# A change to a kernel

A Trainium2 kernel in raw Bass. Each change is traced through the code before it is run; then its result is given, and at the end why.

## The inputs

From the reference program:

~~~python
D_MODEL = 1024
BATCH = 1
SEQ = 512
DEPTH = 1
GRID_W = 64
HEAD_DIM = 64
ATTN_HEADS = 8
ATTN_KV_HEADS = 2
ATTN_GROUP = ATTN_HEADS // ATTN_KV_HEADS
ROPE_THETA = 10000.0
Q_BLOCK = 128
HGRN_HEADS = 8
HGRN_KEY_DIM = 64
HGRN_VAL_DIM = 64
HGRN_CHUNK = 32
ATTN_WIDTH = ATTN_HEADS * HEAD_DIM
KV_WIDTH = ATTN_KV_HEADS * HEAD_DIM
HGRN_KW = HGRN_HEADS * HGRN_KEY_DIM
HGRN_VW = HGRN_HEADS * HGRN_VAL_DIM
D_FF = 2816
NORM_EPS = 1e-6
IN_SPLITS = (ATTN_WIDTH, KV_WIDTH, KV_WIDTH, HGRN_KW, HGRN_KW, HGRN_KW, HGRN_VW, HGRN_VW, D_MODEL, D_MODEL)
IN_WIDTH = 3 * KV_WIDTH + ATTN_WIDTH - KV_WIDTH + 3 * HGRN_KW + 2 * HGRN_VW + 2 * D_MODEL
kernel_name = "hybrid_gqa_axial_hgrn2_macaron"
_drawn_inputs = setup_inputs
def setup_inputs(seed: int = 0) -> dict:
    key = jax.random.key(seed)
    ks = jax.random.split(key, 20)
    f32 = jnp.float32
    def w(k, shape, fan_in):
        return jax.random.normal(k, shape, f32) * (fan_in ** -0.5)
    def gain(k, shape):
        return 1.0 + 0.02 * jax.random.normal(k, shape, f32)
    return {
        "x": jax.random.normal(ks[0], (BATCH, SEQ, D_MODEL), f32),
        "ffn1_norm_g": gain(ks[1], (DEPTH, D_MODEL)),
        "ffn1_w_gate": w(ks[2], (DEPTH, D_MODEL, D_FF), D_MODEL),
        "ffn1_w_up": w(ks[3], (DEPTH, D_MODEL, D_FF), D_MODEL),
        "ffn1_w_down": w(ks[4], (DEPTH, D_FF, D_MODEL), D_FF),
        "mix_norm_g": gain(ks[5], (DEPTH, D_MODEL)),
        "w_in": w(ks[6], (DEPTH, D_MODEL, IN_WIDTH), D_MODEL),
        "q_norm_g": gain(ks[7], (DEPTH, HEAD_DIM)),
        "k_norm_g": gain(ks[8], (DEPTH, HEAD_DIM)),
        "hgrn_lb_logits": 0.1 * jax.random.normal(ks[9], (2, DEPTH + 1, HGRN_KW), f32),
        "hgrn_out_norm_g": gain(ks[10], (DEPTH, HGRN_VW)),
        "w_branch_attn": w(ks[11], (DEPTH, ATTN_WIDTH, D_MODEL), ATTN_WIDTH),
        "w_branch_hgrn": w(ks[12], (DEPTH, HGRN_VW, D_MODEL), HGRN_VW),
        "w_out": w(ks[13], (DEPTH, D_MODEL, D_MODEL), D_MODEL),
        "ffn2_norm_g": gain(ks[14], (DEPTH, D_MODEL)),
        "ffn2_w_gate": w(ks[15], (DEPTH, D_MODEL, D_FF), D_MODEL),
        "ffn2_w_up": w(ks[16], (DEPTH, D_MODEL, D_FF), D_MODEL),
        "ffn2_w_down": w(ks[17], (DEPTH, D_FF, D_MODEL), D_FF),
        "final_norm_g": gain(ks[18], (D_MODEL,)),
    }
def setup_inputs(seed=0):
    import zlib
    import numpy as np
    out = dict(_drawn_inputs(seed))
    spreads = {}
    factors = {'ffn1_norm_g': 5.869,
     'mix_norm_g': 5.759,
     'q_norm_g': 8.0,
     'k_norm_g': 8.0,
     'hgrn_lb_logits': 8.0,
     'hgrn_out_norm_g': 8.0,
     'ffn2_norm_g': 7.548,
     'final_norm_g': 2.91}
    for name, (base, spread) in spreads.items():
        noise = np.random.default_rng([zlib.crc32(name.encode()), seed]).standard_normal(out[name].shape)
        drawn = base * np.exp(spread * noise) if base else spread * noise
        out[name] = __import__('jax').numpy.asarray(drawn.astype(out[name].dtype))
    for name, factor in factors.items():
        out[name] = (out[name] * factor).astype(out[name].dtype)
    return out
~~~

## The kernel

This version passes the check below. Parts that the changes do not touch are left out, as marked.

~~~python
from contextlib import ExitStack
import numpy as np
import concourse.bass as bass
from concourse import mybir
F32 = mybir.dt.float32
F32R = mybir.dt.float32r
I32 = mybir.dt.int32
U32 = mybir.dt.uint32
ALU = mybir.AluOpType
ACT = mybir.ActivationFunctionType
AX = mybir.AxisListType
P = 128
D, S, FF = 1024, 512, 2816
HD = 64
NH, NKV = 8, 2
HH = 8
CHUNK = 32
NCH = S // CHUNK
EPS = 1e-6
KT = D // P
FT = FF // P
ST = S // P
UW = KT * P
DW = FT // 2 * P
RAW_SLOTS, W_SLOTS, AHEAD = 2, 4, 3
PAIRS = HH // 2
LINE = 256
STREAMS = [("up1", 2 * FT, UW), ("down1", 2 * KT, DW), ("proj", 26, UW), ("gates", 2 * KT, UW),
           ("branch", KT, UW),
           ("wout", KT, UW), ("up2", 2 * FT, UW), ("down2", 2 * KT, DW)]
BASE, WIDTH = {}, []
for _name, _count, _width in STREAMS:
    BASE[_name] = len(WIDTH)
    WIDTH += [_width] * _count
UNITS = len(WIDTH)
PROJ = ([("av", 0), ("ak", 0)] + [("aq", t) for t in range(4)] + [("hi", t) for t in range(4)]
        + [("hf", h) for h in range(4)] + [("hq", t) for t in range(4)]
        + [("hf", h) for h in range(4, HH)] + [("hg", t) for t in range(4)])
V_TILES = {i: w for w, i in enumerate(i for i, (kind, _) in enumerate(PROJ) if kind in ("av", "hi"))}
FIRST_ITEM = 9
GATES_ATTN, GATES_SILU, GATES_TILE = [0, 1], [2, 3], [[4], [5], [6], [7], [8], [9, 10], [11], [12, 13]]
GATE_PLACES = ([("x", n) for n in range(6)] + [("hq", 0), ("spare", 0), ("hgate", 0), ("hq", 1), ("hq", 2), ("hgate", 1),
               ("hq", 3), ("hgate", 2), ("k_in0", 0), ("k_in1", 0)])
GATES_LAST = [14, 15]
TILES = 2 * PAIRS
SCRATCH = 2048
ITEMS = 4 * ST
MIX_CONSTS = [("cos", S), ("sin", S), ("keep", S), ("mask", 2 * P), ("head_mean", P), ("swap", P)]
MIX_COLS = sum(w for _, w in MIX_CONSTS)
def build(nc, xT_in, up1, down1, proj, gates, branch, wout, up2, down2, mix_const, small_const, gains, lb_logits, x_spill, outT):
    with ExitStack() as ctx:
        def sb(name, shape, dt=F32):
            return ctx.enter_context(nc.sbuf_tensor(name, shape, dt))
        def sem(name):
            return ctx.enter_context(nc.semaphore(name))
        small = sb("small", [P, 2 * P])
        ones, ident = small[:, 0:P], small[:, P:2 * P]
        norm_v, norm_y, norm_t = (sb(n, [P, ST]) for n in ("norm_v", "norm_y", "norm_t"))
        gain = sb("gain", [P, 42])
        gq8 = sb("gq8", [P, 1])
        lbl = sb("lbl", [P, 2, HH])
        lb, one_minus_lb, lb_minus_one = (sb(n, [P, HH]) for n in ("lb", "one_minus_lb", "lb_minus_one"))
        lbt = sb("lbt", [P, 2, HH])
        neg_max, prob_sum = sb("neg_max", [P, ITEMS, 2]), sb("prob_sum", [P, ITEMS, 2])
        inv_sum = sb("inv_sum", [P, ITEMS, 2])
        pad_at = -(-nc.sbuf_base // 32) * 32
        big_at = -(-(pad_at + 32) // LINE) * LINE
        sb("to_line", [P, (big_at - pad_at) // 4])
        xT = sb("xT", [P, KT, S])
        h_hi, h_lo = sb("h_hi", [P, KT, S], F32R), sb("h_lo", [P, KT, S], F32R)
        raw = sb("raw", [P, RAW_SLOTS, DW])
        w_hi, w_lo = sb("w_hi", [P, W_SLOTS, DW], F32R), sb("w_lo", [P, W_SLOTS, DW], F32R)
        rs = sb("rs", [P, S])
        sq_sum = sb("sq_sum", [P, S])
        sq = sb("sq", [P, S])
        REGION = 110 * 1024
# ... lines 77 to 80 left out
        def at(name, kib, shape, dt=F32):
            n = 4 * int(np.prod(shape[1:]))
            assert kib * 1024 + n <= REGION, name
            return nc.alloc_sbuf_tensor_at(name, shape, dt, offset=region_at + int(kib * 1024))
        assert ffn_words * 4 <= 88 * 1024
        g_hi, g_lo = at("g_hi", 0, [P, FT, S], F32R), at("g_lo", 44, [P, FT, S], F32R)
        gn, sg, un = at("gn", 88, [P, S]), at("sg", 90, [P, S]), at("un", 92, [P, S])
        forget = at("forget", 0, [P, HH, S])
        yb = at("yb", 0, [P, 2 * PAIRS, S], F32R)
        ya_hi, ya_lo = at("ya_hi", 16, [P, 4, S], F32R), at("ya_lo", 24, [P, 4, S], F32R)
        hq, hgate = at("hq", 32, [P, 4, S]), at("hgate", 40, [P, 4, S])
        v_h = at("v_h", 48, [P, ST, S])
        consts = at("consts", 56, [P, MIX_COLS])
        c = {}
        col = 0
        for name, width in MIX_CONSTS:
            c[name] = consts[:, col:col + width]
            col += width
        qk = at("qk", 64, [P, 5, S])
        v_a = at("v_a", 74, [P, ST, P])
        prob = at("prob", 76, [P, 2, S])
        prob_t = at("prob_t", 80, [P, 2, ST, P])
        q_cos = prob
        v_tmp = at("v_tmp", 85, [P, S])
        q_sq, q_ms, q_rs, q_t = (at(n, 87 + 2 * i, [P, S]) for i, n in enumerate(("q_sq", "q_ms", "q_rs", "q_t")))
        silu_tmp = [q_sq, q_ms, q_rs, q_t]
        k_in = [at("k_in0", 64, [P, S]), sq_sum]
        b_cum = [at("b_cum0", 66, [P, S]), at("b_cum1", 68, [P, S]), at("b_cum2", 78, [P, S])]
        k_sc = [at("k_sc0", 70, [P, S]), at("k_sc1", 72, [P, S])]
        q_sc, k_end = at("q_sc", 74, [P, S]), at("k_end", 76, [P, S])
        k_nat = sq
        v_exp = [at("v_exp0", 88, [P, ST, HD, 4]), at("v_exp1", 80, [P, ST, HD, 4])]
        state = at("state", 84, [P, HD, NCH])
        sc_m = [at("sc_m0", 96, [P, 2, S]), at("sc_m1", 100, [P, 2, S])]
        decay = [at("decay0", 104, [P, 2, S])[:].rearrange("p a b -> p (a b)"),
                 xT[:, 6:8, :].rearrange("p a b -> p (a b)")]
        spare = at("spare", 108, [P, 1, S])
        o_ms, o_rs = at("o_ms", 92, [P, S]), at("o_rs", 94, [P, S])
        o_t = at("o_t", 56, [P, S])
        o_u = at("o_u", 58, [P, S])
        m_hi, m_lo = at("m_hi", 66, [P, KT, S], F32R), at("m_lo", 48, [P, KT, S], F32R)
        places = {"x": xT, "hq": hq, "hgate": hgate, "spare": spare, "k_in0": k_in[0][:].unsqueeze(1),
                  "k_in1": k_in[1][:].unsqueeze(1)}
        gate_at = [places[name][:, n, :] for name, n in GATE_PLACES]
        ps = ctx.enter_context(nc.psum_tensor("ps", [P, 8, S], F32))
        UP_BANKS, RES_BANKS, MEAN_BANK, Y_BANKS = (0, 2), 4, 6, (6, 7)
        raw_loaded = [sem(f"raw_loaded{i}") for i in range(RAW_SLOTS)]
        x_loaded = [sem(f"x_loaded{n}") for n in range(KT)]
        const_loaded, small_loaded, mix_loaded = sem("const_loaded"), sem("small_loaded"), sem("mix_loaded")
        hi_done, lo_done, unit_done = sem("hi_done"), sem("lo_done"), sem("unit_done")
        x_done, sq_done, sum_done = sem("x_done"), sem("sq_done"), sem("sum_done")
        hh_done, h_done, mean_done = sem("hh_done"), sem("h_done"), sem("mean_done")
        diag_done, spread_done, rs_done = sem("diag_done"), sem("spread_done"), sem("rs_done")
        gate_read, up_read, sig_done = sem("gate_read"), sem("up_read"), sem("sig_done")
        prod_done, act_done, ghi_done, glo_done = sem("prod_done"), sem("act_done"), sem("ghi_done"), sem("glo_done")
        dve_seq, act_seq, pool_seq = sem("dve_seq"), sem("act_seq"), sem("pool_seq")
        lb_loaded, lb_exp, lb_ready = sem("lb_loaded"), sem("lb_exp"), sem("lb_ready")
        proj_read = sem("proj_read")
        vt_done, vn_done = sem("vt_done"), sem("vn_done")
        qsq_done, qms_done, qeps_done, qr_done = sem("qsq_done"), sem("qms_done"), sem("qeps_done"), sem("qr_done")
        cos_done = sem("cos_done")
        qn_done, qswap_done, rope_done = sem("qn_done"), sem("qswap_done"), sem("rope_done")
        s_done, nm_done, p_done, pt_done = sem("s_done"), sem("nm_done"), sem("p_done"), sem("pt_done")
        pta_done, ptb_done, pv_done = sem("pta_done"), sem("ptb_done"), sem("pv_done")
        inv_done, pn_done, yahi_done, yalo_done = sem("inv_done"), sem("pn_done"), sem("yahi_done"), sem("yalo_done")
        fs_done, sl_done, sil_done = sem("fs_done"), sem("sl_done"), sem("sil_done")
        k_done, lf_done, b_done = sem("k_done"), sem("lf_done"), sem("b_done")
        d1_done, d3_done = sem("d1_done"), sem("d3_done")
        e5_done = sem("e5_done")
        e1_done, e2_done, e3_done, e4_done = sem("e1_done"), sem("e2_done"), sem("e3_done"), sem("e4_done")
        qs_done, ks_done, ke_done, qe_done = sem("qs_done"), sem("ks_done"), sem("ke_done"), sem("qe_done")
        sc_done, scm_done, kt_done, kn_done = sem("sc_done"), sem("scm_done"), sem("kt_done"), sem("kn_done")
        zero_done, vexp_done, con_done, state_done = sem("zero_done"), sem("vexp_done"), sem("con_done"), sem("state_done")
        o_done, osq_done, oms_done = sem("o_done"), sem("osq_done"), sem("oms_done")
        oeps_done, or_done, on_done, ybhi_done, yblo_done = (sem(n) for n in (
            "oeps_done", "or_done", "on_done", "ybhi_done", "yblo_done"))
        spilled, x_back, sgate_done = sem("spilled"), sem("x_back"), sem("sgate_done")
        br_read, m_done, mhi_done, mlo_done = sem("br_read"), sem("m_done"), sem("mhi_done"), sem("mlo_done")
        scaled, out_dve, out_pool, out_stored = sem("scaled"), sem("out_dve"), sem("out_pool"), sem("out_stored")
        POOL_OUT = (5, 6, 7)
        RAW_CREDIT, W_CREDIT, BANK_CREDIT = RAW_SLOTS, W_SLOTS, 2
        block = ctx.enter_context(nc.Block())
        last = UNITS - 1
        @block.sync
        def _(sp):
            for name, count, width in STREAMS:
                src, base = dict(up1=up1, down1=down1, proj=proj, gates=gates, branch=branch, wout=wout, up2=up2, down2=down2)[name], BASE[name]
                with sp.Fori(0, count // 2) as it:
                    for i in range(2):
                        sp.wait_ge(lo_done, 2 * it + base + i + 1)
                        sp.dma_start(raw[:, i, 0:width], src[2 * it + i, :, :]).then_inc(raw_loaded[i], 16)
            for n in (0, 1, 5, 2, 3, 6, 4, 7):
                if n in POOL_OUT:
                    sp.wait_ge(out_pool, n - POOL_OUT[0] + 1)
                else:
                    sp.wait_ge(out_dve, n + 1)
                sp.dma_start(outT[:, n, :], xT[:, n, :]).then_inc(out_stored, 16)
            sp.wait_ge(out_stored, 16 * KT)
        @block.gpsimd
        def _(pool):
            def accumulate(first, n_of, a):
                pool.wait_ge(sq_done, a + 1)
                if a == 0:
                    pool.sem_inc(sum_done, 1)
                elif a < KT:
                    pool.wait_ge(sum_done, a)
                    nc.gpsimd.tensor_tensor(sq_sum[:], sq_sum[:], (sq, un)[a % 2][:], ALU.add).then_inc(sum_done, 1)
                elif first:
# ... lines 189 to 201 left out
            for m in range(5):
                pool.wait_ge(qn_done, m + 1)
                if m >= 2:
                    pool.wait_ge(rope_done, m - 1)
                nc.gpsimd.tensor_tensor(q_cos[:, m % 2, :], qk[:, m, :], c["cos"], ALU.mult).then_inc(cos_done, 1)
            chunks = lambda t: t.rearrange("p (n c) -> p n c", c=CHUNK)
            def key(u):
                pool.wait_ge(fs_done, u + 1)
                if u == 0:
                    pool.wait_ge(s_done, 2 * ITEMS)
                if u >= 2:
                    pool.wait_ge(ks_done, u - 1)
                nc.gpsimd.tensor_scalar(k_in[u % 2][:], forget[:, u, :], lb_minus_one[:, u:u + 1], one_minus_lb[:, u:u + 1],
                                        ALU.mult, ALU.add).then_inc(k_done, 1)
            def to_end(u):
                pool.wait_ge(b_done, u + 1)
                if u == 0:
                    pool.wait_ge(pt_done, 2 * ITEMS)
                else:
                    pool.wait_ge(kt_done, u)
                b3 = chunks(b_cum[u % 3][:])
                end = b3[:, :, 0 if u % 2 else CHUNK - 1]
                nc.gpsimd.tensor_tensor(chunks(k_end[:]), end.unsqueeze(2).to_broadcast([P, NCH, CHUNK]), b3,
                                        ALU.subtract).then_inc(d3_done, 1)
            def query(u):
                pool.wait_ge(e1_done, u + 1)
                pool.wait_ge(sil_done, u // 2 + 1)
                nc.gpsimd.tensor_tensor(q_sc[:], q_sc[:], hq[:, u // 2, :], ALU.mult).then_inc(qs_done, 1)
            def key_to_end(u):
                pool.wait_ge(e3_done, u + 1)
                nc.gpsimd.tensor_tensor(k_end[:], k_end[:], k_in[u % 2][:], ALU.mult).then_inc(ke_done, 1)
# ... lines 233 to 272 left out
        def _(act):
            A = nc.scalar.activation
# ... lines 275 to 280 left out
            act.sem_inc(unit_done, W_CREDIT)
            def split_hi(cst, it=0, width=None):
                if isinstance(it, int):
                    if cst + 4 * it > last:
                        return
                    width = WIDTH[cst + 4 * it]
                act.wait_ge(raw_loaded[cst % 2], 16 * (cst // 2 + 1) + 32 * it)
                act.wait_ge(unit_done, cst + 1 + 4 * it)
                A(w_hi[:, cst % 4, 0:width], raw[:, cst % 2, 0:width], ACT.Copy).then_inc(hi_done, 1)
            def x_tile(r, it, q, split):
                n = 2 * it + q
# ... lines 292 to 304 left out
                def up_body(it, static):
                    for q in range(2):
                        f = f0 + 2 * it + q
                        split_hi(base + 2 * q + AHEAD, it, UW)
                        split_hi(base + 2 * q + 1 + AHEAD, it, UW)
                        act.wait_ge(gate_read, f + 1 + BANK_CREDIT)
                        A(sg[:], gn[:], ACT.Sigmoid).then_inc(sig_done, 1)
                        act.wait_ge(act_done, f + 1)
                        A(g_hi[:, 2 * it + q, :], un[:], ACT.Copy).then_inc(ghi_done, 1)
# ... lines 314 to 317 left out
                def down_body(it):
                    for q in range(2):
                        for w in range(2):
                            split_hi(base + 2 * q + w + AHEAD, it, DW)
                        x_tile(r, it, q, split=k == 1)
# ... lines 323 to 338 left out
            def prob_t_copy(q):
                act.wait_ge(pt_done, 2 * q + 1)
                if q:
                    act.wait_ge(pv_done, q)
                A(prob_t[:, 0, :, :].rearrange("p a b -> p (a b)"), ps[:, 4, :], ACT.Copy).then_inc(pta_done, 1)
            def exp_scores(q):
                for a in range(2):
                    act.wait_ge(nm_done, 2 * q + 1 + a)
                    if q:
                        act.wait_ge(pt_done, 2 * q - 1 + a)
                    A(prob[:, a, :], ps[:, 2 + a, :], ACT.Exp, bias=neg_max[:, q, a:a + 1],
                      accum_out=prob_sum[:, q, a:a + 1]).then_inc(p_done, 1)
            def normalize_probs(q):
                act.wait_ge(inv_done, q + 1)
                for a in range(2):
                    A(prob[:, a, :], prob[:, a, :], ACT.Copy, scale=inv_sum[:, q, a:a + 1]).then_inc(pn_done, 1)
            def y_hi(t):
                act.wait_ge(pv_done, 4 * t + 4)
                A(ya_hi[:, t, :], ps[:, Y_BANKS[t % 2], :], ACT.Copy).then_inc(yahi_done, 1)
            def sigmoids():
                act.wait_ge(proj_read, len(PROJ) + BANK_CREDIT)
                for j in range(HH):
                    A(forget[:, j, :], forget[:, j, :], ACT.Sigmoid).then_inc(fs_done, 1)
                    if j >= 4:
                        act.wait_ge(sil_done, j - 3)
                    A(silu_tmp[j % 4][:], (hq, hgate)[j // 4][:, j % 4, :], ACT.Sigmoid).then_inc(sl_done, 1)
                nc.scalar.preload_act_table_set("natural_log_exp_and_others")
            act.dma_start(consts[:], mix_const).then_inc(mix_loaded, 16)
            act.wait_ge(h_done, 16)
            act.dma_start(x_spill, xT[:]).then_inc(spilled, 16)
            nc.scalar.preload_act_table_set("natural_log_exp_and_others")
            base = BASE["proj"]
            for i, (kind, t) in enumerate(PROJ):
# ... lines 372 to 374 left out
                if 3 <= i <= 7:
                    m = i - 3
                    act.wait_ge(qms_done, m + 1)
                    if m:
                        act.wait_ge(qn_done, m)
                    A(q_ms[:], ps[:, 4, :], ACT.Copy, bias=EPS).then_inc(qeps_done, 1)
                    act.wait_ge(qeps_done, m + 1)
# ... lines 382 to 388 left out
                if kind in ("ak", "aq"):
                    m = i - 1
                    act.wait_ge(proj_read, i + 1 + BANK_CREDIT)
                    if m:
                        act.wait_ge(qms_done, m)
                    A(q_sq[:], qk[:, m, :], ACT.Square).then_inc(qsq_done, 1)
                w = V_TILES.get(i - 1)
                if w is not None:
# ... lines 397 to 407 left out
            def log_f(u):
                act.wait_ge(k_done, u + 1)
                A(forget[:, u, :], forget[:, u, :], ACT.Ln, bias=lb[:, u:u + 1], scale=one_minus_lb[:, u:u + 1]).then_inc(lf_done, 1)
            def exponentials(u):
# ... lines 412 to 423 left out
                A(decay[u % 2].rearrange("p (e n) -> p e n", n=NCH)[:, :, n],
                  ends.unsqueeze(1).to_broadcast([P, HD, NCH - 1]), ACT.Exp).then_inc(e5_done, 1)
                act.wait_ge(e1_done, u + 1)
                A(k_sc[u % 2][:], k_sc[u % 2][:], ACT.Exp, scale=-1.0).then_inc(e2_done, 1)
# ... lines 428 to 431 left out
            def norm_exp(t):
                act.wait_ge(oms_done, t + 1)
                A(o_ms[:], ps[:, 6, :], ACT.Copy, bias=EPS).then_inc(oeps_done, 1)
                act.wait_ge(oeps_done, t + 1)
                A(o_rs[:], o_ms[:], ACT.Ln).then_inc(act_seq, 1)
                act.wait_ge(act_seq, 5 + t + 1)
                A(o_rs[:], o_rs[:], ACT.Exp, scale=-0.5).then_inc(or_done, 1)
            def yb_hi(t):
                act.wait_ge(on_done, t + 1)
                A(yb[:, 2 * t, :], o_u[:], ACT.Copy).then_inc(ybhi_done, 1)
            def keys_to_sbuf(u):
                act.wait_ge(kt_done, u + 1)
                if u:
                    act.wait_ge(con_done, u)
                A(k_nat[:], ps[:, 6, :], ACT.Copy).then_inc(kn_done, 1)
            def outputs_to_sbuf(t):
                act.wait_ge(o_done, 2 * t + 2)
                if t:
                    act.wait_ge(on_done, t)
                A(o_t[:], ps[:, 7, :], ACT.Copy)
                A(o_ms[:], ps[:, 7, :], ACT.Square).then_inc(osq_done, 1)
# ... lines 453 to 500 left out
            def wout_body(it):
                for q in range(4):
                    n = 4 * it + q
                    split_hi(base + q + AHEAD, it, UW)
                    x_tile(2, 2 * it, q, True)
# ... lines 506 to 509 left out
        def _(dve):
            V = nc.vector
            seq = [0]
            def link(ins):
                seq[0] += 1
                ins.then_inc(dve_seq, 1)
                dve.wait_ge(dve_seq, seq[0])
            def tt(out, a, b, op):
                return V.tensor_tensor(out, a, b, op)
            def stt(out, a, s, b, op0, op1):
                return V.scalar_tensor_tensor(out, a, s, b, op0, op1)
            def split_lo(cst, it=0, width=None):
                if isinstance(it, int):
                    if cst + 4 * it > last:
                        return
                    width = WIDTH[cst + 4 * it]
                dve.wait_ge(hi_done, cst + 1 + 4 * it)
                tt(w_lo[:, cst % 4, 0:width], raw[:, cst % 2, 0:width], w_hi[:, cst % 4, 0:width].bitcast(F32),
                   ALU.subtract).then_inc(lo_done, 1)
            def newton(y, v, tmp):
                link(tt(tmp, y, y, ALU.mult))
                link(stt(tmp, tmp, -0.5, v, ALU.mult, ALU.mult))
                return stt(y, tmp, 1.5, y, ALU.add, ALU.mult)
            def rms_factor(m):
                dve.wait_ge(mean_done, m + 1)
                link(V.tensor_scalar(norm_v[:], ps[:, MEAN_BANK, 0:ST], 1.0 / D, EPS, ALU.mult, ALU.add))
                link(V.tensor_scalar(norm_y[:].bitcast(I32), norm_v[:].bitcast(I32), -0.5, float(0x5F3759DF), ALU.mult, ALU.add))
                for _ in range(3):
                    link(newton(norm_y[:], norm_v[:], norm_t[:]))
                tt(sq[:].rearrange("p (a b) -> p a b", b=P), ident.unsqueeze(1).to_broadcast([P, ST, P]),
                   norm_y[:].unsqueeze(2).to_broadcast([P, ST, P]), ALU.mult).then_inc(diag_done, 1)
            def rms_rows(m):
                dve.wait_ge(spread_done, m + 1)
                V.tensor_copy(rs[:], ps[:, MEAN_BANK, :]).then_inc(rs_done, 1)
                dve.wait_ge(rs_done, m + 1)
            def h_tile(r, it, q):
                n = 2 * it + q
                dve.wait_ge(hh_done, 8 * r + n + 1)
                stt(h_lo[:, n, :], xT[:, n, :], gain[:, bass.ds(8 * r + n, 1)], h_hi[:, n, :].bitcast(F32),
                    ALU.mult, ALU.subtract).then_inc(h_done, 1)
            def residual(r, it, q, done, factor):
                n = 2 * it + q
                dve.wait_ge(unit_done, done)
                stt(xT[:, n, :], ps[:, RES_BANKS + q % 2, :], factor, xT[:, n, :], ALU.mult, ALU.add).then_inc(x_done, 1)
            def ffn(k):
                base, f0 = BASE[f"up{k}"], FT * (k - 1)
                def up_body(it, first=False):
                    for q in range(2):
# ... lines 558 to 564 left out
                        dve.wait_ge(unit_done, c0 + 4 * it + 1 + W_CREDIT)
                        tt(gn[:], ps[:, UP_BANKS[0] + q, :], rs[:], ALU.mult).then_inc(gate_read, 1)
                        if not (first and q == 0):
                            split_lo(c0 + 1 + AHEAD, it, UW)
                        dve.wait_ge(unit_done, c0 + 1 + 4 * it + 1 + W_CREDIT)
                        tt(un[:], ps[:, UP_BANKS[1] + q, :], rs[:], ALU.mult).then_inc(up_read, 1)
                        dve.wait_ge(up_read, f + 1 + BANK_CREDIT)
                        tt(un[:], un[:], gn[:], ALU.mult).then_inc(prod_done, 1)
                        dve.wait_ge(prod_done, f + 1)
                        dve.wait_ge(sig_done, f + 1)
                        tt(un[:], un[:], sg[:], ALU.mult).then_inc(act_done, 1)
                        dve.wait_ge(ghi_done, f + 1)
                        tt(g_lo[:, 2 * it + q, :], un[:], g_hi[:, 2 * it + q, :].bitcast(F32), ALU.subtract).then_inc(glo_done, 1)
                        dve.wait_ge(glo_done, f + 1)
                up_body(0, True)
# ... lines 580 to 583 left out
                def down_body(it):
                    for q in range(2):
                        for w in range(2):
                            split_lo(base + 2 * q + w + AHEAD, it, DW)
                        residual(r, it, q, base + 2 * q + 1 + 4 * it + 1 + W_CREDIT, 0.5)
                        if k == 1:
                            h_tile(r, it, q)
# ... lines 591 to 602 left out
            def y_lo(t):
                dve.wait_ge(yahi_done, t + 1)
                tt(ya_lo[:, t, :], ps[:, Y_BANKS[t % 2], :], ya_hi[:, t, :].bitcast(F32), ALU.subtract).then_inc(yalo_done, 1)
            def inverse_sums(q):
                dve.wait_ge(p_done, 2 * q + 2)
                V.reciprocal(inv_sum[:, q, :], prob_sum[:, q, :]).then_inc(inv_done, 1)
            def attention_step(q):
                if 0 <= q - 1 < ITEMS:
                    dve.wait_ge(pt_done, 2 * q)
                    V.tensor_copy(prob_t[:, 1, :, :].rearrange("p a b -> p (a b)"), ps[:, 5, :]).then_inc(ptb_done, 1)
                if 0 <= q < ITEMS:
                    for a in range(2):
                        dve.wait_ge(s_done, 2 * q + 1 + a)
                        V.reduce_max(neg_max[:, q, a:a + 1], ps[:, 2 + a, :], AX.X, negate=True).then_inc(nm_done, 1)
            def lower_bound():
                dve.wait_ge(lb_loaded, 16)
                link(tt(lb[:], lbl[:, 0, :], lbl[:, 1, :], ALU.max))
                tt(lbt[:, 0, :], lbl[:, 0, :], lb[:], ALU.subtract)
                tt(lbt[:, 1, :], lbl[:, 1, :], lb[:], ALU.subtract).then_inc(lb_ready, 1)
                V.tensor_scalar(gq8[:], gain[:, 32:33], HD ** -0.5, None, ALU.mult)
                dve.wait_ge(lb_exp, 1)
                link(tt(lb[:], lbt[:, 0, :], lbt[:, 1, :], ALU.add))
                link(V.reciprocal(lb[:], lb[:]))
                link(tt(lb[:], lb[:], lbt[:, 0, :], ALU.mult))
                link(V.tensor_scalar(one_minus_lb[:], lb[:], -1.0, 1.0, ALU.mult, ALU.add))
                link(V.tensor_scalar(lb_minus_one[:], lb[:], -1.0, None, ALU.add))
            def silu(j):
                dve.wait_ge(sl_done, j + 1)
                dst = (hq, hgate)[j // 4][:, j % 4, :]
                tt(dst, dst, silu_tmp[j % 4][:], ALU.mult).then_inc(sil_done, 1)
            base = BASE["proj"]
            for i, (kind, t) in enumerate(PROJ):
                if i == 2:
                    lower_bound()
                if 3 <= i <= 7:
                    m = i - 3
                    dve.wait_ge(qr_done, m + 1)
                    link(newton(q_rs[:], q_ms[:], q_t[:]))
                    stt(qk[:, m, :], qk[:, m, :], gain[:, 33:34] if m == 0 else gq8[:], q_rs[:],
                        ALU.mult, ALU.mult).then_inc(qn_done, 1)
                    dve.wait_ge(qn_done, m + 1)
                if 0 <= i - FIRST_ITEM - 1 < ITEMS:
                    inverse_sums(i - FIRST_ITEM - 1)
                if i != 1:
                    split_lo(base + i + AHEAD)
                if i == 0:
                    rms_factor(1)
                    split_lo(base + 1 + AHEAD)
                    rms_rows(1)
                if i - FIRST_ITEM >= 6 and (i - FIRST_ITEM) % 4 == 2:
                    y_lo((i - FIRST_ITEM) // 4 - 1)
                w = V_TILES.get(i)
                if w:
                    dve.wait_ge(vt_done, w)
                dst = {"av": v_tmp[:], "hi": v_tmp[:], "ak": qk[:, 0, :], "aq": qk[:, min(1 + t, 4), :], "hf": forget[:, t, :],
                       "hq": hq[:, t % 4, :], "hg": hgate[:, t % 4, :]}[kind]
                dve.wait_ge(unit_done, base + i + 1 + W_CREDIT)
                tt(dst, ps[:, i % 2, :], rs[:], ALU.mult).then_inc(proj_read, 1)
                if 4 <= i <= 8:
                    m = i - 4
                    dve.wait_ge(mix_loaded, 16)
                    dve.wait_ge(qswap_done, m + 1)
                    link(tt(q_t[:], ps[:, 5 - 2 * (m % 2), :], c["sin"], ALU.mult))
                    dve.wait_ge(cos_done, m + 1)
                    tt(qk[:, m, :], q_cos[:, m % 2, :], q_t[:], ALU.add).then_inc(rope_done, 1)
                    dve.wait_ge(rope_done, m + 1)
                attention_step(i - FIRST_ITEM)
            gate_base = BASE["gates"]
            def gate_lo(g):
                split_lo(gate_base + g + AHEAD)
            def gate_evac(g):
                if g == 0:
                    dve.wait_ge(spilled, 16)
                dve.wait_ge(unit_done, gate_base + g + 1 + W_CREDIT)
                tt(gate_at[g], ps[:, g % 2, :], rs[:], ALU.mult).then_inc(proj_read, 1)
            chunks = lambda t: t.rearrange("p (n c) -> p n c", c=CHUNK)
            def cumulate(u):
                b, turn = b_cum[u % 3], slice(None, None, -1 if u % 2 else 1)
                dve.wait_ge(lf_done, u + 1)
                if u >= 3:
                    dve.wait_ge(o_done, u - 2)
                V.tensor_tensor_scan(b[:, turn], c["keep"], forget[:, u, turn], 0.0, ALU.mult, ALU.add).then_inc(b_done, 1)
                dve.wait_ge(b_done, u + 1)
                b3 = chunks(b[:])
                mid = b3[:, :, CHUNK // 2 if u % 2 else CHUNK // 2 - 1]
                tt(chunks(k_sc[u % 2][:]), b3, mid.unsqueeze(2).to_broadcast([P, NCH, CHUNK]), ALU.subtract).then_inc(d1_done, 1)
            def normalize(t):
                dve.wait_ge(or_done, t + 1)
                link(newton(o_rs[:], o_ms[:], o_u[:]))
                link(stt(o_t[:], o_t[:], gain[:, 34 + t:35 + t], o_rs[:], ALU.mult, ALU.mult))
                tt(o_u[:], o_t[:], hgate[:, t, :], ALU.mult).then_inc(on_done, 1)
                dve.wait_ge(on_done, t + 1)
            def yb_lo(t):
                dve.wait_ge(ybhi_done, t + 1)
                tt(yb[:, 2 * t + 1, :], o_u[:], yb[:, 2 * t, :].bitcast(F32), ALU.subtract).then_inc(yblo_done, 1)
                dve.wait_ge(yblo_done, t + 1)
            def query_key(u):
                par = u % 2
                dve.wait_ge(e2_done, u + 1)
                tt(k_sc[par][:], k_sc[par][:], k_in[par][:], ALU.mult).then_inc(ks_done, 1)
                dve.wait_ge(e4_done, u + 1)
                tt(b_cum[u % 3][:], b_cum[u % 3][:], hq[:, u // 2, :], ALU.mult).then_inc(qe_done, 1)
            def mask_scores(u):
                dve.wait_ge(sc_done, u + 1)
                if u >= 2:
                    dve.wait_ge(o_done, u - 1)
                d = u % 2
                V.copy_predicated(sc_m[d][:].rearrange("p a (j b) -> p (a j) b", b=P),
                                  c["mask"][:, P * d:P * (d + 1)].bitcast(U32).unsqueeze(1).to_broadcast([P, 2 * ST, P]),
                                  ps[:, 2:4, :].rearrange("p a (j b) -> p (a j) b", b=P)).then_inc(scm_done, 1)
            def scan_states(u):
                dve.wait_ge(con_done, u + 1)
                dve.wait_ge(e5_done, u + 1)
                if u:
                    dve.wait_ge(o_done, u)
                turn = slice(None, None, -1 if u % 2 else 1)
                con, flat = ps[:, 4:6, :].rearrange("p a b -> p (a b)"), state[:].rearrange("p e n -> p (e n)")
                V.tensor_tensor_scan(flat[:, turn], decay[u % 2][:, turn], con[:, turn], 0.0, ALU.mult, ALU.add).then_inc(state_done, 1)
# ... lines 721 to 763 left out
            for n in range(KT):
# ... lines 765 to 768 left out
                tt(ga, ps[:, bank, :], ga, ALU.mult)
                tt(gb, ps[:, bank + 1, :], gb, ALU.mult).then_inc(br_read, 1)
                dve.wait_ge(br_read, n + 1 + BANK_CREDIT)
                tt(ga, ga, gb, ALU.add).then_inc(m_done, 1)
                dve.wait_ge(mhi_done, n + 1)
                tt(m_lo[:, n, :], ga, m_hi[:, n, :].bitcast(F32), ALU.subtract).then_inc(mlo_done, 1)
            base = BASE["wout"]
            def wout_body(it):
                for q in range(4):
                    split_lo(base + q + AHEAD, it, UW)
                    residual(2, 2 * it, q, base + q + 4 * it + 1 + W_CREDIT, 1.0)
                    h_tile(2, 2 * it, q)
# ... lines 781 to 786 left out
            for n in range(POOL_OUT[0]):
                dve.wait_ge(scaled, n + 1)
                tt(xT[:, n, :], xT[:, n, :], rs[:], ALU.mult).then_inc(out_dve, 1)
        @block.tensor
        def _(pe):
            T = nc.tensor
            def product(bank, slot, tiles, moving_hi, moving_lo, first_wait=None, start=True, stop=True, off=0):
                for j in range(tiles):
                    if first_wait:
                        first_wait(j)
                    cols = slice(P * (off + j), P * (off + j + 1))
                    T.matmul(ps[:, bank, :], w_hi[:, slot, cols], moving_hi(j), start=start and j == 0, stop=False)
                    T.matmul(ps[:, bank, :], w_hi[:, slot, cols], moving_lo(j), start=False, stop=False)
                    ins = T.matmul(ps[:, bank, :], w_lo[:, slot, cols], moving_hi(j), start=False,
                                   stop=stop and j == tiles - 1)
                return ins
            def h_unit(bank, cst, wait=None):
                return product(bank, cst % 4, KT, lambda j: h_hi[:, j, :], lambda j: h_lo[:, j, :], wait)
            def h_wait(m):
                return lambda j: pe.wait_ge(h_done, 8 * m + j + 1)
# ... lines 807 to 818 left out
            def spread(m):
                pe.wait_ge(diag_done, m + 1)
                T.matmul(ps[:, MEAN_BANK, :], ones, sq[:], start=True, stop=True).then_inc(spread_done, 1)
            def ffn(k):
                base, f0, m = BASE[f"up{k}"], FT * (k - 1), 2 * (k - 1)
                def up_body(it, first=False):
                    for q in range(2):
                        for w, read in ((0, gate_read), (1, up_read)):
                            cst = base + 2 * q + w
                            pe.wait_ge(lo_done, cst + 4 * it + 1 + RAW_CREDIT)
                            pe.wait_ge(read, f0 + 2 * it + q + 1)
                            wait = h_wait(m) if first and q == 0 and w == 0 else None
                            h_unit(UP_BANKS[w] + q, cst, wait).then_inc(unit_done, 1)
                            if first and 2 * q + w == (2 if m == 0 else 0):
                                mean(m)
                            if first and 2 * q + w == (3 if m == 0 else 1):
                                spread(m)
# ... lines 836 to 839 left out
                def down_body(it, first=False):
                    for q in range(2):
                        pe.wait_ge(x_done, 8 * r + 2 * it + q + 1)
                        for w in range(2):
                            cst = base + 2 * q + w
                            pe.wait_ge(lo_done, cst + 4 * it + 1 + RAW_CREDIT)
                            wait = (lambda j: pe.wait_ge(glo_done, f0 + FT // 2 * w + j + 1)) if first and q == 0 else None
                            product(RES_BANKS + q, cst % 4, FT // 2, lambda j: g_hi[:, FT // 2 * w + j, :],
                                    lambda j: g_lo[:, FT // 2 * w + j, :], wait, start=w == 0, stop=w == 1).then_inc(unit_done, 1)
# ... lines 849 to 853 left out
            def scores(q):
                t, qt = q // 4, q % 4
                if q == 0:
                    pe.wait_ge(rope_done, 5)
                for a in range(2):
                    if q:
                        pe.wait_ge(p_done, 2 * q - 1 + a)
                    rows = slice(HD * a, HD * (a + 1))
                    T.matmul(ps[:, 2 + a, :], qk[rows, 1 + t, P * qt:P * (qt + 1)], qk[rows, 0, :],
                             start=True, stop=True).then_inc(s_done, 1)
            def prob_transposes(q):
                for a, ev in ((0, pta_done), (1, ptb_done)):
                    pe.wait_ge(pn_done, 2 * q + 1 + a)
                    if q:
                        pe.wait_ge(ev, q)
                    for j in range(ST):
                        ins = T.transpose(ps[:, 4 + a, P * j:P * (j + 1)], prob[:, a, P * j:P * (j + 1)], ident)
                    ins.then_inc(pt_done, 1)
            def weighted(q):
# ... lines 873 to 881 left out
                for j in range(ST):
                    for a in range(2):
                        rows = slice(HD * a, HD * (a + 1))
                        ins = T.matmul(ps[rows, Y_BANKS[t % 2], P * qt:P * (qt + 1)], v_a[:, j, rows], prob_t[:, a, j, :],
                                       start=j == 0, stop=j == ST - 1)
                ins.then_inc(pv_done, 1)
            def items(q):
                if 0 <= q - 2 < ITEMS:
                    weighted(q - 2)
                if 0 <= q - 1 < ITEMS:
                    prob_transposes(q - 1)
                if 0 <= q < ITEMS:
                    scores(q)
            for i, (kind, t) in enumerate(PROJ):
                cst = base + i
                pe.wait_ge(lo_done, cst + 1 + RAW_CREDIT)
                pe.wait_ge(proj_read, i + 1)
                h_unit(i % 2, cst, h_wait(1) if i == 0 else None).then_inc(unit_done, 1)
                if i == 0:
                    mean(1)
                if i == 1:
                    spread(1)
                    pe.wait_ge(mix_loaded, 16)
                w = V_TILES.get(i - 1)
                if w is not None:
                    pe.wait_ge(proj_read, i + BANK_CREDIT)
                    if w:
                        pe.wait_ge(vn_done, w)
                    for j in range(ST):
                        ins = T.transpose(ps[:, 7, P * j:P * (j + 1)], v_tmp[:, P * j:P * (j + 1)], ident)
                    ins.then_inc(vt_done, 1)
                if 2 <= i <= 6:
                    m = i - 2
                    pe.wait_ge(qsq_done, m + 1)
                    if m:
                        pe.wait_ge(qeps_done, m)
                    T.matmul(ps[:, 4, :], c["head_mean"], q_sq[:], start=True, stop=True).then_inc(qms_done, 1)
                if 3 <= i <= 7:
                    m = i - 3
                    pe.wait_ge(qn_done, m + 1)
                    if m >= 2:
                        pe.wait_ge(rope_done, m - 1)
                    T.matmul(ps[:, 5 - 2 * (m % 2), :], c["swap"], qk[:, m, :], start=True, stop=True).then_inc(qswap_done, 1)
                items(i - FIRST_ITEM)
            def gate_unit(g):
                cst = BASE["gates"] + g
                pe.wait_ge(lo_done, cst + 1 + RAW_CREDIT)
                pe.wait_ge(proj_read, len(PROJ) + g + 1)
                h_unit(g % 2, cst).then_inc(unit_done, 1)
            def gate_first_half(g):
                cst = BASE["gates"] + g
                pe.wait_ge(lo_done, cst + 1 + RAW_CREDIT)
                pe.wait_ge(proj_read, len(PROJ) + g + 1)
                product(g % 2, cst % 4, KT // 2, lambda j: h_hi[:, j, :], lambda j: h_lo[:, j, :], stop=False)
            def gate_second_half(g):
                cst = BASE["gates"] + g
                product(g % 2, cst % 4, KT // 2, lambda j: h_hi[:, KT // 2 + j, :], lambda j: h_lo[:, KT // 2 + j, :],
                        start=False, off=KT // 2).then_inc(unit_done, 1)
            for q, g in zip(range(len(PROJ) - FIRST_ITEM, ITEMS + 3), GATES_ATTN):
                gate_unit(g)
                items(q)
            for g in GATES_SILU:
                gate_unit(g)
            head_rows = (slice(0, HD), slice(HD, P))
            def mean_square(t):
                pe.wait_ge(osq_done, t + 1)
                pe.wait_ge(kn_done, min(2 * t + 3, TILES))
                T.matmul(ps[:, 6, :], c["head_mean"], o_ms[:], start=True, stop=True).then_inc(oms_done, 1)
            def key_transposes(u):
                pe.wait_ge(ke_done, u + 1)
                if u >= 3 and u % 2:
                    pe.wait_ge(oeps_done, u // 2)
                if u:
                    pe.wait_ge(kn_done, u)
                for j in range(ST):
                    ins = T.transpose(ps[:, 6, P * j:P * (j + 1)], k_end[:, P * j:P * (j + 1)], ident)
                ins.then_inc(kt_done, 1)
            def chunk_scores(u):
                pe.wait_ge(qs_done, u + 1)
                pe.wait_ge(ks_done, u + 1)
                if u:
                    pe.wait_ge(scm_done, u)
                for j in range(ST):
                    cols = slice(P * j, P * (j + 1))
                    for a, rows in enumerate(head_rows):
                        ins = T.matmul(ps[:, 2 + a, cols], k_sc[u % 2][rows, cols], q_sc[rows, cols], start=True, stop=True)
                ins.then_inc(sc_done, 1)
            def contributions(u):
# ... lines 970 to 1018 left out
            for n in range(KT):
                bank = 2 * ((n + 1) % 2)
                pe.wait_ge(lo_done, base + n + 1 + RAW_CREDIT)
                pe.wait_ge(br_read, n + 1)
                if n == 1:
# ... lines 1024 to 1026 left out
                product(bank + 1, slot, 4, lambda j: yb[:, 2 * j, :], lambda j: yb[:, 2 * j + 1, :],
                        (lambda j: pe.wait_ge(yblo_done, j + 1)) if n == 0 else None, off=4).then_inc(unit_done, 1)
            base = BASE["wout"]
            def wout_body(it, first=False):
                for q in range(4):
                    cst = base + q
                    pe.wait_ge(lo_done, cst + 4 * it + 1 + RAW_CREDIT)
                    pe.wait_ge(x_done, 8 + 4 * it + q + 1)
                    wait = (lambda j: pe.wait_ge(mlo_done, j + 1)) if first and q == 0 else None
                    product(RES_BANKS + q % 2, cst % 4, KT, lambda j: m_hi[:, j, :], lambda j: m_lo[:, j, :], wait).then_inc(unit_done, 1)
            wout_body(0, True)
# ... lines 1038 to 1041 left out
def kernel(**inputs):
# ... lines 1043 to 1045 left out
    def square_units(w, order):
        t = w.reshape(w.shape[0] // P, P, w.shape[1])
        return np.stack([np.ascontiguousarray(t[:, :, cols].transpose(1, 0, 2)).reshape(P, -1) for cols in order])
    def block(j):
        return np.arange(P * j, P * (j + 1))
    def up(k):
        gate = square_units(a[f"ffn{k}_w_gate"][0], [block(j) for j in range(FT)])
        upw = square_units(a[f"ffn{k}_w_up"][0], [block(j) for j in range(FT)])
        return np.stack([gate, upw], axis=1).reshape(2 * FT, P, UW)
    def down(k):
        w = square_units(a[f"ffn{k}_w_down"][0], [block(j) for j in range(KT)])
        return np.ascontiguousarray(w.reshape(KT, P, 2, DW).transpose(0, 2, 1, 3)).reshape(2 * KT, P, DW)
    at, start = {}, 0
    for name, width in (("aq", NH * HD), ("ak", P), ("av", P), ("hq", S), ("ff", S), ("fb", S), ("hi", S), ("hg", S),
                        ("ga", D), ("gb", D)):
        at[name] = start
        start += width
    head = np.arange(HD)
    def cols(kind, t):
        if kind == "aq":
            return at["aq"] + np.concatenate([HD * t + head, HD * (t + 4) + head])
        if kind == "hf":
            return at[("ff", "fb")[t % 2]] + block(t // 2)
        return at[kind] + block(t)
    w_in = a["w_in"][0]
    proj = square_units(w_in, [cols(kind, t) for kind, t in PROJ])
    pair_rows = np.concatenate([np.concatenate([HD * t + head, HD * (t + 4) + head]) for t in range(4)])
    branches = np.concatenate([a["w_branch_attn"][0][pair_rows], a["w_branch_hgrn"][0]], axis=0)
    branch = square_units(branches, [block(j) for j in range(KT)])
    gates = [square_units(w_in, [cols(g, j) for j in range(KT)]) for g in ("ga", "gb")]
    gates = np.stack(gates, axis=1).reshape(2 * KT, P, UW)
    wout = square_units(a["w_out"][0], [block(j) for j in range(KT)])
    def column_tiles(v):
        return v.reshape(-1, P).T
    gains = np.concatenate([column_tiles(a["ffn1_norm_g"][0]), column_tiles(a["mix_norm_g"][0]), column_tiles(a["ffn2_norm_g"][0]),
                            column_tiles(a["final_norm_g"]), np.concatenate([a["q_norm_g"][0]] * 2)[:, None],
                            np.concatenate([a["k_norm_g"][0]] * 2)[:, None], column_tiles(a["hgrn_out_norm_g"][0]),
                            (np.arange(P)[:, None] // CHUNK == np.arange(4)[None]).astype(np.float32)], axis=1)
    lb = a["hgrn_lb_logits"].reshape(2, 2, PAIRS, 2, HD).transpose(3, 4, 1, 2, 0).reshape(P, 2, HH)
    grid_w, n_freq = 64, HD // 4
    inv = (np.float32(10000.0) ** (-np.arange(n_freq, dtype=np.float32) / np.float32(n_freq))).astype(np.float32)
    pos = np.arange(S)
    ang = np.concatenate([(pos // grid_w).astype(np.float32)[:, None] * inv, (pos % grid_w).astype(np.float32)[:, None] * inv], axis=1)
    p = np.arange(P)
    cos = np.cos(ang).astype(np.float32)[:, p % 32].T
    sin = np.sin(ang).astype(np.float32)[:, p % 32].T * np.where(p % HD < 32, -1.0, 1.0)[:, None]
    keep = np.broadcast_to(pos[None] % CHUNK != 0, (P, S))
    same = p[:, None] // CHUNK == p[None] // CHUNK
    mask = np.concatenate([same & (p[:, None] <= p[None]), same & (p[:, None] >= p[None])], axis=1)
    swap = (p // HD * HD + (p % HD + 32) % HD)[:, None] == p[None]
    head_mean = (p[:, None] // HD == p[None] // HD) / HD
    consts = np.concatenate([cos, sin, keep, mask, head_mean, swap], axis=1).astype(np.float32)
    xT = a["x"][0].reshape(S, KT, P).transpose(2, 1, 0)
    arrays = {
        "xT": xT, "up1": up(1), "down1": down(1), "proj": proj, "gates": gates, "branch": branch, "wout": wout, "up2": up(2), "down2": down(2),
        "mix_const": consts, "small_const": np.concatenate([np.ones((P, P)), np.eye(P)], axis=1).astype(np.float32), "gains": gains, "lb_logits": lb,
    }
    arrays = {k: np.ascontiguousarray(v) for k, v in arrays.items()}
    nc = bacc.Bacc("TRN2", target_bir_lowering=False, num_devices=1, dynamic_dma_scratch_size=SCRATCH)
    args = [nc.dram_tensor(f"{k}_dram", v.shape, F32, kind="ExternalInput").ap() for k, v in arrays.items()]
    out = nc.dram_tensor("outT_dram", (P, KT, S), F32, kind="ExternalOutput").ap()
    x_spill = nc.dram_tensor("x_spill_dram", (P, KT, S), F32, kind="Internal").ap()
    build(nc, *args, x_spill, out)
    got = run_bass_kernel_spmd(nc, [{f"{k}_dram": v for k, v in arrays.items()}], core_ids=[0]).results[0]["outT_dram"]
    return np.ascontiguousarray(np.asarray(got).transpose(2, 1, 0).reshape(1, S, D))
~~~

## The check

Each version is built for the chip and then run in the instruction-level simulator with its race detector on. The run must end, and the outputs must be finite and agree with the reference within bounds. A version can fail by a data race, a semaphore race, a deadlock, NaN or inf, wrong values, a read of memory that it has not written, or a refusal by the build. The simulator fills memory that was never written with NaN and refuses most reads of bytes that still belong to an earlier tile.

## Change 1, to the kernel above

~~~diff
--- before.py
+++ after.py
@@ -45,7 +45,7 @@
 TILES = 2 * PAIRS
 SCRATCH = 2048
 ITEMS = 4 * ST
-MIX_CONSTS = [("cos", S), ("sin", S), ("keep", S), ("mask", 2 * P), ("head_mean", P), ("swap", P)]
+MIX_CONSTS = [("cos", S), ("sin", S), ("keep", S), ("mask", 2 * P), ("head_mean", P)]
 MIX_COLS = sum(w for _, w in MIX_CONSTS)
 def build(nc, xT_in, up1, down1, proj, gates, branch, wout, up2, down2, mix_const, small_const, gains, lb_logits, x_spill, outT):
     with ExitStack() as ctx:
@@ -101,6 +101,7 @@
         prob = at("prob", 76, [P, 2, S])
         prob_t = at("prob_t", 80, [P, 2, ST, P])
         q_cos = prob
+        q_swap = [at("q_swap0", 16, [P, S]), at("q_swap1", 18, [P, S])]
         v_tmp = at("v_tmp", 85, [P, S])
         q_sq, q_ms, q_rs, q_t = (at(n, 87 + 2 * i, [P, S]) for i, n in enumerate(("q_sq", "q_ms", "q_rs", "q_t")))
         silu_tmp = [q_sq, q_ms, q_rs, q_t]
@@ -139,7 +140,8 @@
         vt_done, vn_done = sem("vt_done"), sem("vn_done")
         qsq_done, qms_done, qeps_done, qr_done = sem("qsq_done"), sem("qms_done"), sem("qeps_done"), sem("qr_done")
         cos_done = sem("cos_done")
-        qn_done, qswap_done, rope_done = sem("qn_done"), sem("qswap_done"), sem("rope_done")
+        qn_done, rope_done = sem("qn_done"), sem("rope_done")
+        qswap_done = [sem(f"qswap_done{i}") for i in range(2)]
         s_done, nm_done, p_done, pt_done = sem("s_done"), sem("nm_done"), sem("p_done"), sem("pt_done")
         pta_done, ptb_done, pv_done = sem("pta_done"), sem("ptb_done"), sem("pv_done")
         inv_done, pn_done, yahi_done, yalo_done = sem("inv_done"), sem("pn_done"), sem("yahi_done"), sem("yalo_done")
@@ -164,7 +166,20 @@
         @block.sync
         def _(sp):
             for name, count, width in STREAMS:
-                src, base = dict(up1=up1, down1=down1, proj=proj, gates=gates, branch=branch, wout=wout, up2=up2, down2=down2)[name], BASE[name]
+                if name == "proj":
+                    for i in range(count):
+                        if 3 <= i - 2 <= 7:
+                            m = i - 5
+                            sp.wait_ge(qn_done, m + 1)
+                            if m >= 2:
+                                sp.wait_ge(rope_done, m - 1)
+                            for at_row in range(0, P, 32):
+                                sp.dma_start(q_swap[m % 2][at_row:at_row + 32, :],
+                                             qk[at_row ^ 32:(at_row ^ 32) + 32, m, :]).then_inc(qswap_done[m % 2], 16)
+                        sp.wait_ge(lo_done, BASE[name] + i + 1)
+                        sp.dma_start(raw[:, i % 2, 0:width], proj[i, :, :]).then_inc(raw_loaded[i % 2], 16)
+                    continue
+                src, base = dict(up1=up1, down1=down1, gates=gates, branch=branch, wout=wout, up2=up2, down2=down2)[name], BASE[name]
                 with sp.Fori(0, count // 2) as it:
                     for i in range(2):
                         sp.wait_ge(lo_done, 2 * it + base + i + 1)
@@ -661,8 +676,8 @@
                 if 4 <= i <= 8:
                     m = i - 4
                     dve.wait_ge(mix_loaded, 16)
-                    dve.wait_ge(qswap_done, m + 1)
-                    link(tt(q_t[:], ps[:, 5 - 2 * (m % 2), :], c["sin"], ALU.mult))
+                    dve.wait_ge(qswap_done[m % 2], 64 * (m // 2 + 1))
+                    link(tt(q_t[:], q_swap[m % 2][:], c["sin"], ALU.mult))
                     dve.wait_ge(cos_done, m + 1)
                     tt(qk[:, m, :], q_cos[:, m % 2, :], q_t[:], ALU.add).then_inc(rope_done, 1)
                     dve.wait_ge(rope_done, m + 1)
@@ -916,12 +931,6 @@
                     if m:
                         pe.wait_ge(qeps_done, m)
                     T.matmul(ps[:, 4, :], c["head_mean"], q_sq[:], start=True, stop=True).then_inc(qms_done, 1)
-                if 3 <= i <= 7:
-                    m = i - 3
-                    pe.wait_ge(qn_done, m + 1)
-                    if m >= 2:
-                        pe.wait_ge(rope_done, m - 1)
-                    T.matmul(ps[:, 5 - 2 * (m % 2), :], c["swap"], qk[:, m, :], start=True, stop=True).then_inc(qswap_done, 1)
                 items(i - FIRST_ITEM)
             def gate_unit(g):
                 cst = BASE["gates"] + g
@@ -1092,9 +1101,8 @@
     keep = np.broadcast_to(pos[None] % CHUNK != 0, (P, S))
     same = p[:, None] // CHUNK == p[None] // CHUNK
     mask = np.concatenate([same & (p[:, None] <= p[None]), same & (p[:, None] >= p[None])], axis=1)
-    swap = (p // HD * HD + (p % HD + 32) % HD)[:, None] == p[None]
     head_mean = (p[:, None] // HD == p[None] // HD) / HD
-    consts = np.concatenate([cos, sin, keep, mask, head_mean, swap], axis=1).astype(np.float32)
+    consts = np.concatenate([cos, sin, keep, mask, head_mean], axis=1).astype(np.float32)
     xT = a["x"][0].reshape(S, KT, P).transpose(2, 1, 0)
     arrays = {
         "xT": xT, "up1": up(1), "down1": down(1), "proj": proj, "gates": gates, "branch": branch, "wout": wout, "up2": up(2), "down2": down(2),
~~~

### Trace

1. The hunks, in the diff's order.
 - `MIX_CONSTS` loses `("swap", P)`, so `MIX_COLS` falls from 2048 to 1920.
 - `q_swap` is new: two `[P, S]` fp32 buffers at 16 and 18 KiB of the region.
 - `qswap_done` becomes a list of two semaphores.
 - On SP, the proj stream becomes an unrolled loop. For i = 5..9 it waits and issues four 32-row copies from `qk` to `q_swap[m % 2]`, then loads `raw`.
 - On DVE, the wait becomes `64 * (m // 2 + 1)` and the operand becomes `q_swap[m % 2]`.
 - On PE, the swap matmul into banks 5 and 3 goes, with its waits on `qn_done` and `rope_done`.
 - On the host, `swap` leaves the concatenated constants.

2. Constants. The order is cos, sin, keep, mask, head_mean, of widths 512+512+512+256+128 = 1920 columns, on both the host and the device. `swap` was last, so no other offset moves. Nothing printed still uses `c["swap"]`. The tile ends at 56 KiB + 7680 bytes, below `qk` at 64 KiB. This hunk is consistent.

3. The address of `q_swap`. It takes 16..20 KiB, while `forget` is 16 KiB and ends at 16. `ya_hi` starts at 16 KiB, so slots 0 and 1 are `ya_hi[:, 0]` and `ya_hi[:, 1]`. Could `y_hi(0)` write while a swap is pending? It waits `pv_done` 4, which follows `scores(0)` with `pe.wait_ge(rope_done, 5)`. Each rope increment follows the linked `q_t` product that reads `q_swap`, so all five reads are over. On the earlier side the bytes are `g_hi`, read by the down1 matmuls. The copies wait on `qn_done`, which follows DVE's evacuation of proj units, and PE computes those after down1. The lifetimes are disjoint.

4. The permutation. The old matrix has a one at [k, p] where `k // 64 * 64 + (k % 64 + 32) % 64 == p`, so out[p] = qk[p ^ 32]. The copies for `at_row` 0, 32, 64, 96 read rows from 32, 0, 96, 64. That is the same exchange. Source and destination are plain fp32 SBUF slices with partitions in dim 0, which an SP DMA may take. The DVE product now has both inputs, `q_swap` and `c["sin"]`, starting at partition 0, so no quadrant mismatch arises.

5. Semaphore counts for the copies. Each m gives 4 × 16 = 64. Slot 0 carries m = 0, 2, 4 and waits 64, 128, 192; slot 1 carries m = 1, 3 and waits 64, 128. Could a later group fill an earlier group's count? Copies for m = 2 follow `sp.wait_ge(rope_done, 1)`, and rope 0 follows the wait at 64. The Trainium skill's DMA page warns about two DMAs sharing a semaphore when a partial count is awaited. Here only the whole of one group is awaited, with no later group in flight, so the count is unambiguous. The same rope wait orders the overwrite of slot 0 after its read. Rope's write of `qk[:, m, :]` also follows the full count, so the copies have finished reading.

6. Position of the new waits on SP. SP issues in program order, and an unmet wait holds all later loads. At i = 5, m = 0: `sp.wait_ge(qn_done, m + 1)` asks for 1, and only afterwards comes the load of `proj[5]`. Is `qn_done` 1 reachable without that load?

7. The producer. DVE raises `qn_done` only in `if 3 <= i <= 7`, with m = i - 3, so the first increment comes in trip i = 3. Pool's `qn_done, m + 1` guards its read of `qk[:, m, :]`, which leaves no place for an initial credit.

8. DVE's first trips, with `BASE["proj"]` = 44 + 16 = 60 and AHEAD = 3.
 - i = 0: `split_lo(63)`, `rms_factor(1)`, `split_lo(64)`, then evacuation of unit 60.
 - i = 1: no split, by `if i != 1`, then evacuation of unit 61.
 - i = 2: `lower_bound()`, then `split_lo(60 + 2 + 3)` = `split_lo(65)`.
 - i = 3: the Newton step and the `qn_done` increment.
 So `split_lo(65)` precedes the first `qn_done` on the same in-order engine.

9. What `split_lo(65)` needs. 65 is below `last`, so the early return is not taken, and `dve.wait_ge(hi_done, 66)` stands. The printed `split_hi` gives the matching increment only after `act.wait_ge(raw_loaded[1], 16 * 33)`, that is 528. The loads on slot 1 are the odd units 1, 3, ..., 65, and unit 65 is the 33rd. The units up to 63 give only 512. Unit 65 is `proj[5]`, the very load that SP holds behind `qn_done`.

10. Could the index be off by one through the credits? The lead is carried by `lo_done`: loading unit c waits for `lo_done` ≥ c + 1, and the two-slot credit means unit c - 2 has been split. For unit 65 that is unit 63, already split in DVE trip 0. Thus `lo_done` would allow the load; only the new `qn_done` wait forbids it. `hi_done` is compared with cst + 1, a count from zero. The ACT call lines in the proj loop are left out, but no order of them can supply the missing 16 to `raw_loaded[1]`.

11. The cycle is therefore: SP at i = 5 waits for DVE trip 3; DVE trip 2 waits in `split_lo(65)` for ACT; ACT's split of unit 65 waits for SP's load of `proj[5]`. Before, SP loaded two slots ahead with no wait on `qn_done`, and PE held the swap behind `qn_done` after its own unit, outside this chain.

12. The remaining places. Removing the matmul frees banks 5 and 3 before attention and deletes the waits that served only it; `pe.wait_ge(mix_loaded, 16)` stays for `head_mean`. Later trips repeat the relation: SP at i = 6 wants `qn_done` 2 from DVE trip 4, while `split_lo(66)` sits in trip 3. Every one of the five waits is too early.

13. Forecast: lifetimes, counts and permutation hold, but the load of proj unit 5 is queued behind a result that needs that load. The cycle does not depend on timing and closes before any copy into `q_swap` is issued, so the run should stop for ever in the projection stage.

Verdict before the run: it deadlocks (chance of passing: 2 in 100).

### Result

The version deadlocked.

~~~text
DeadlockException: Deadlock detected!
simulate(): machine quiescent with 13 timeline(s) still parked — deadlock:
  Core 0: SP waits for DVE, DVE waits for ACT, ACT waits for SP.
  The program has branches, so an instruction said to be still to come may never run.
  Core 0: SP is stuck at I-160 (DMACopy, kernel.py:177): qn_done (Sem146) is 0 and must be >= 1. DVE I-2148 (TensorScalarPtr, kernel.py:535) would add 1, but comes 5 instructions after I-2138, where DVE is stuck; 4 more instructions would add to it.
  Core 0: DVE is stuck at I-2138 (TensorTensor, kernel.py:533): hi_done (Sem113) is 65 and must be >= 66. ACT I-864 (Activation, kernel.py:304) would add 1, but comes 1 instruction after I-863, where ACT is stuck; 64 more instru
~~~

## Trying a fix

Steps 6 to 11 found it: SP's I-160 holds `proj[5]` for `qn_done` 1, DVE's I-2138 wants `hi_done` 66, and ACT's I-863 waits for SP. The copies for m must follow load m + 7, which `split_lo` takes just before the swap wait.

~~~diff
--- before.py
+++ after.py
@@ -169,6 +169,6 @@
                 if name == "proj":
                     for i in range(count):
-                        if 3 <= i - 2 <= 7:
-                            m = i - 5
+                        if 8 <= i <= 12:
+                            m = i - 8
                             sp.wait_ge(qn_done, m + 1)
                             if m >= 2:
~~~

DVE raises `qn_done` m + 1 in trip m + 3, before it splits proj unit m + 6, and reads the swap in trip m + 4, after unit m + 7. Both units are now loaded before the copies, and load m + 8 needs the split of m + 6 anyway. All five waits are then reachable, with counts unchanged. The risks are an ACT dependency in left-out lines and a race hidden by the early stop; neither looks likely. Chance of passing: 88 in 100.

The patched version passed the check.

The run confirms that all five swap waits are reachable and that the outputs agree; the patched version was not run on a chip. The patch cures the fault and, on the printed lines, gives up nothing. "The copies for m must follow load m + 7" is too strong: on DVE's printed lines load m + 5 suffices, since `qn_done` m + 1 precedes `split_lo(66 + m)`. ACT's split calls there are left out, so the printed lines do not show whether ACT needs a later load before it can serve `qn_done`.

## Why change 1 failed

The deciding rule is that an engine stops at an unmet wait and issues nothing behind it; it comes from the code and the message. Before the change SP's loads waited only for `lo_done`, which DVE raises for units already loaded, so no load stood behind a result that needed that same load. The Trainium skill's hang page lists unsatisfiable waits as a cause of hangs, so a chip would hang too (not run).

The trace in hindsight. The forecast was right. Steps 6 to 9 decided it, and step 11 named the cycle. Step 10 leaned on left-out lines for the ACT calls and for the initial `lo_done` credit, and said so for the calls; the message confirms that ACT waits for SP. The failing run stopped before any swap copy, so it tests neither the permutation, the lifetime of `q_swap` nor the 64-per-group counts. The patched version keeps those lines and passes, which supports steps 3 to 5 in the simulator only, and all together, not each alone.

To carry over. When a wait on a computed result is put into a queue that also issues prefetch loads, list the loads the producer must consume before that result, and check that each is issued ahead of the wait.
